# A change to a kernel

A Trainium2 kernel in raw Bass. Each change is traced through the code before it is run; then its result is given, and at the end why.

## The inputs

From the reference program:

~~~python
D_MODEL = 1024
BATCH = 1
SEQ = 512
DEPTH = 2
N_A = DEPTH // 2
N_B = DEPTH - N_A
PLE_DIM = 256
N_HEADS = 16
HEAD_DIM = 64
ROPE_DIM = 32
QK_DIM = HEAD_DIM + ROPE_DIM
Q_LORA = 384
KV_LORA = 256
MIX_WIDTH = N_HEADS * HEAD_DIM
MLA_IN = Q_LORA + KV_LORA + ROPE_DIM + MIX_WIDTH
SB_IN = 2 * MIX_WIDTH
ROPE_THETA = 10000.0
Q_BLOCK = 128
EPS = 1e-6
N_A_LAYERS = DEPTH // 2
N_B_LAYERS = DEPTH - N_A_LAYERS
CHUNK = 128
A_EXPAND = 2
A_WIDTH = A_EXPAND * D_MODEL
A_GROUPS = 16
A_GROUP_DIM = A_WIDTH // A_GROUPS
N_Q_HEADS = D_MODEL // HEAD_DIM
N_KV_HEADS = max(1, N_Q_HEADS // 8)
Q_PER_KV = N_Q_HEADS // N_KV_HEADS
B_WIDTH = N_Q_HEADS * HEAD_DIM
KV_WIDTH = N_KV_HEADS * HEAD_DIM
WINDOW = 128
EPS_2 = 1e-5
_drawn_inputs = setup_inputs
def setup_inputs(seed=0):
    out = dict(first_inputs(seed))
    for name, value in second_inputs(seed + 1).items():
        if name != "x":
            out[name + "_2"] = value
    return out
def setup_inputs(seed=0):
    import zlib
    import numpy as np
    out = dict(_drawn_inputs(seed))
    spreads = {}
    factors = {'mla_ln_g': 8.0,
     'mla_q_norm_g': 8.0,
     'mla_kv_norm_g': 8.0,
     'mla_q_head_g': 8.0,
     'mla_k_head_g': 8.0,
     'kv_ln_g': 8.0,
     'sb_ln_g': 8.0,
     'a_norm_g_2': 8.0,
     'a_ln_g_2': 31.36,
     'a_ln_b_2': 28.855,
     'a_bs_2': 8.0,
     'kv_norm_g_2': 23.258,
     'b_kv_2': 19.404,
     'b_norm_g_2': 21.512,
     'b_bq_2': 8.0,
     'b_sinks_2': 182.264,
     'final_norm_g_2': 20.359}
    for name, (base, spread) in spreads.items():
        noise = np.random.default_rng([zlib.crc32(name.encode()), seed]).standard_normal(out[name].shape)
        drawn = base * np.exp(spread * noise) if base else spread * noise
        out[name] = __import__('jax').numpy.asarray(drawn.astype(out[name].dtype))
    for name, factor in factors.items():
        out[name] = (out[name] * factor).astype(out[name].dtype)
    return out
~~~

## The kernel

This version passes the check below. Parts that the changes do not touch are left out, as marked.

~~~python
import numpy as np
from contextlib import ExitStack
import concourse.bass as bass
from concourse import mybir
F32 = mybir.dt.float32
F32R = mybir.dt.float32r
I32 = mybir.dt.int32
ALU = mybir.AluOpType
ACT = mybir.ActivationFunctionType
AX = mybir.AxisListType
P = 128
T = 512
MB = T // P
D = 1024
KD = D // P
HEADS = 16
PAIRS = HEADS // 2
HD = 64
ROPE = 32
# ... lines 20 to 24 left out
KVW = 256
# ... lines 26 to 30 left out
QRY_COL = [0, 128, 384, 768]
TRI = 1280
PIECES = [([(1, 512, 384), (2, 896, 384)], 512, TRI), ([(0, 0, 512)], 0, 512)]
def constants():
    i = np.arange(P)
    half = ROPE // 2
# ... lines 37 to 54 left out
    at, cols = 0, {}
    for name, a in parts.items():
        cols[name] = (at, at + a.shape[1])
# ... lines 58 to 65 stand in the diff
class Chain:
    def __init__(self, eng, sem):
        self.eng, self.sem, self.n, self.off = eng, sem, 0, 0
    def mark(self, ins):
        ins.then_inc(self.sem, 1)
# ... lines 71 to 85 left out
def build(nc, ctx, ins, out, cols):
    sems = {}
    def S(name):
        if name not in sems:
            sems[name] = ctx.enter_context(nc.semaphore(name))
        return sems[name]
    base = 16512
    at = [base]
# ... lines 94 to 100 left out
    a0h, a0l = keep("a0h", [P, KD, T], F32R), keep("a0l", [P, KD, T], F32R)
    stage = [keep(f"stage{s}", [P, 2, T]) for s in range(4)]
    w_hi = [keep(f"w_hi{s}", [P, 2, T], F32R) for s in range(2)]
    w_lo = [keep(f"w_lo{s}", [P, 2, T], F32R) for s in range(2)]
    SG = at[0]
    sg = keep("sg", [P, KD, T])
    tmp = [keep(f"tmp{s}", [P, T]) for s in range(2)]
    SGM = at[0]
    sgm = [keep(f"sgm{s}", [P, T]) for s in range(2)]
    sq = [keep(f"sq{s}", [P, T]) for s in range(2)]
    acc = keep("acc", [P, T])
    rstd = keep("rstd", [P, T])
# ... lines 113 to 124 left out
    pos_i = keep("pos_i", [MB, P], I32)
# ... lines 126 to 132 stand in the diff
        assert of is not None or off + int(np.prod(shape[1:])) * 4 <= nc.sbuf_usable_end, name
        return nc.alloc_sbuf_tensor_at(name, shape, dt, offset=off)
    ps = [nc.alloc_psum_tensor(f"ps{b}", [P, T], F32) for b in range(8)]
# ... lines 136 to 159 left out
    v_sh = put("v_sh", [P, MB, D], 48)
# ... lines 161 to 171 stand in the diff
    v_pair2 = put("v_pair2", [P, MB, P], 10)
# ... lines 173 to 179 left out
    bs_all = put("bs_all", [P, GROUPS, P], 72)
# ... lines 181 to 194 stand in the diff
    pwT = [put(f"pwT{s}", [P, MB, 256], 24 + 4 * s) for s in range(2)]
    bkv_all, bq_all = put("bkv_all", [P, KVW], 82), put("bq_all", [P, D], 0, of=SGM)
    cos2, sin2 = put("cos2", [P, MB, HD], 83), put("sin2", [P, MB, HD], 84)
    sink = put("sink", [P, HEADS], 85)
    out_tok = put("out_tok", [P, MB, D], 32)
    sm = [0]
    def little(*shape):
        n = int(np.prod(shape))
        v = small[:, sm[0]:sm[0] + n]
        sm[0] += n
        if len(shape) == 2:
            v = v.rearrange("p (a b) -> p a b", b=shape[1])
        if len(shape) == 3:
            v = v.rearrange("p (a b c) -> p a b c", b=shape[1], c=shape[2])
        return v
    lat_ss = little(2 * MB)
    kr_ss = little(MB, 1)
# ... lines 212 to 217 stand in the diff
    nrm = little(MB)
# ... lines 219 to 223 left out
    A0 = [(a0h[:, k, :], a0l[:, k, :]) for k in range(KD)]
    A1 = [(a1h[:, k, :], a1l[:, k, :]) for k in range(KD)]
# ... lines 226 to 231 stand in the diff
        first_item[name] = n_items
        n_items += n
    def items(name, a=0, b=99):
        return [first_item[name] + k for k in range(a, b)]
# ... lines 236 to 242 left out
    def columns(a, b, step=T):
        return [(c, min(step, b - c)) for c in range(a, b, step)]
    IQ, IL = items("latent", 0, 3), items("latent", 3, 5)
    w_in, w_sh, w_sb = ins["mla_w_in"][0], ins["w_kv_shared"], ins["sb_w_in"][0]
    w_g, w_b = ins["a_w_in_2"][0], ins["b_w_in_2"][0]
    LINEARS = [
# ... lines 249 to 262 left out
        Linear("g_v", w_g, 8, columns(GW, 2 * GW), True, A0, items("h_g")),
# ... lines 264 to 273 stand in the diff
               "g_out": ("x_new", 24), "b_out": ("x_new", 32),
               "gate1": ("g_read", 0), "g_v": ("g_read", 8), "g_u": ("g_read", 24), "g_g": ("g_read", 40)}
    group_read = []
    for L in LINEARS:
        lin[L.name] = L
        L.load0, L.group0 = len(loads), n_groups
        L.read, L.read0 = read_by.get(L.name, (L.name + "_read", 0))
# ... lines 281 to 287 stand in the diff
        return ps[4 * ((lin["b_out"].group0 + half) % 2) + m]
    def lat_bank(k):
# ... lines 290 to 295 stand in the diff
    def gain(name, k=0, rows=P):
        c = GAIN[name] + k
# ... lines 298 to 304 stand in the diff
    W_SCORES, W_PROBS, W_OUT, W_Q = (4, 6), 0, 2, 3
    @block.sync
    def _(sp_):
        sp_.dma_start(cst[:, :], ins["consts"][:, 0:ncst]).then_inc(S("cst_in"), 16)
        for m in range(MB):
            sp_.dma_start(x_tok[:, m, :], ins["x"][0, m * P:(m + 1) * P, :]).then_inc(S(f"x_in{m}"), 16)
        def load(r, i=None):
            L, k0, nk, c0, w = loads[r]
            src = L.w[k0 * P:(k0 + nk) * P, :].rearrange("(k p) n -> p k n", p=P)
            turn = 0 if i is None else i * (2 * L.lpg)
# ... lines 315 to 321 stand in the diff
                    for r in range(L.load0, L.load0 + 2 * L.lpg):
# ... lines 323 to 334 left out
    def _(pe):
        def three(bank, wh, wl, mh, ml, start, stop):
            pe.matmul(bank, wh, mh, start=start, stop=False)
            pe.matmul(bank, wh, ml, start=False, stop=False)
            return pe.matmul(bank, wl, mh, start=False, stop=stop)
        def group(L, g, i=None, before={}):
# ... lines 341 to 381 left out
        def linear(name, r=None, before={}, late={}):
            L = lin[name]
            if name in LOOPED:
                with pe.Fori(0, L.n // 2) as i:
                    for g in range(2):
# ... lines 387 to 394 stand in the diff
                t = pe.matmul(bank[:, c + m:c + m + 1], acc[:, m * P:(m + 1) * P], ones[:, 0:1], start=True, stop=True)
            t.then_inc(S("norm_done"), 1)
        def norm(r, G):
            bank = ps[4 * ((G + 1) % 2) + 3]
            def sums():
                if r:
                    pe.wait_ge(S(group_read[G - 1][0]), group_read[G - 1][1])
                token_sums(r, bank, 0)
            def spread():
                pe.wait_ge(S("diag_ok"), r + 1)
                pe.matmul(bank[:, :], ones[:, :], sq[0][:, :], start=True, stop=True).then_inc(S("rstd_done"), 1)
            return {6: sums, 7: spread}
# ... lines 407 to 423 left out
            def do():
                G = lin["q_up"].group0
                pe.wait_ge(S(group_read[G - 2][0]), group_read[G - 2][1])
                for k in range(first, last):
                    if k == 4:
                        pe.wait_ge(S("src_ready"), 1)
                    for m in range(MB):
                        t = pe.transpose(ps[lat_bank(k)][:, m * P:(m + 1) * P], proj[:, m, k * P:(k + 1) * P], ident)
                    t.then_inc(S("lat_T"), 1)
# ... lines 433 to 436 left out
        def to_T(s, ring, sem, bank=7):
# ... lines 438 to 479 left out
        def mla_pair(i, first=False, last=False):
# ... lines 481 to 496 left out
        G = lin["kv_up"].group0
# ... lines 498 to 505 left out
        mla_pair(0, first=True)
# ... lines 507 to 528 left out
        pe.wait_ge(S("pT_a"), HEADS)
# ... lines 530 to 532 left out
        linear("sh_k", 1)
# ... lines 534 to 547 stand in the diff
# ... lines 548 to 568 left out
        def sb_step(h, s, pair, scores=True):
# ... lines 570 to 576 left out
        G = lin["sb_q"].group0
        assert G % 2 == 0
        def first_scores():
            pe.wait_ge(S(group_read[G][0]), group_read[G][1])
            pe.wait_ge(S("kq_ok"), 1)
            pe.wait_ge(S("q_twice"), 1)
            sb_scores(0, KQ0)
        linear("sb_q", late={6: first_scores})
        sb_tails(0, 0)
        read, n = group_read[G + 1]
# ... lines 587 to 611 left out
        with pe.Fori(0, GROUPS // 4) as i:
            for s in range(4):
# ... lines 614 to 617 left out
                for c in range(MB):
                    t = pe.matmul(ps[4 + s][:, c * P:(c + 1) * P], v_ring[s][:, c, :], wsT[:, bass.ds(g, 1), :],
                                  start=c == 0, stop=c == MB - 1, skip_group_check=True)
# ... lines 621 to 644 stand in the diff
                bank, c = ps[W_SCORES[s] + n // 2], (n % 2) * 256
                k0 = max(n - 1, 0) * P
                c += P if n == 0 else 0
                w = (n + 1) * P - k0
                to, ks = bank[:, c:c + w], slice(k0, k0 + w)
# ... lines 650 to 660 left out
        def win_values(h, s, e, first=False):
            pe.wait_ge(S("pwT_ok"), h + 1)
            if not first:
                pe.wait_ge(S("ow_read"), h)
            for j in range(MB):
                n = min(256, T - j * P)
                t = pe.matmul(ps[W_OUT][:, j * P:j * P + n], v_dup[:, e, j, :], pwT[s][:, j, 0:n],
                              start=j == 0, stop=j == MB - 1, skip_group_check=True)
# ... lines 669 to 700 stand in the diff
        linear("b_out", before={1: lambda: win_values(HEADS - 1, 1, 1)})
        for k in range(KD):
            pe.wait_ge(S("fin_ready"), k + 1)
            if k % 4 == 0:
                G = lin["b_out"].group0 + k // 4
# ... lines 706 to 718 left out
    def _(act):
        link = Chain(act, S("act_chain"))
        ahead = [0]
        def split_to(r, i=None):
            while ahead[0] <= r:
                split(ahead[0], i)
                ahead[0] += 1
        def split(r, i=None):
            if r >= len(loads):
                return
            L, k0, nk, c0, w = loads[r]
            turn = 0 if i is None else i
# ... lines 731 to 737 stand in the diff
            if name in ROUND:
                act.wait_ge(S("x_new"), 8 * ROUND[name] + k + 1)
                act.activation(h, xT[:, k, :], ACT.Identity, scale=gain(name, k)).then_inc(S("act_hi"), 1)
# ... lines 741 to 745 left out
        def group_done(L, g, i=None):
            act.wait_ge(S("ring_used"), L.load0 + (g + 1) * L.lpg + (0 if i is None else i * 2 * L.lpg))
        def linear(name, read=None, extra=(), first=None, further=False, near=False):
# ... lines 749 to 787 left out
        def chunk(t, k):
            return t[:, k, :] if isinstance(k, int) else t[:, bass.ds(k, 1), :]
# ... lines 790 to 797 left out
        def normed_rows(t, r):
            def read(L, g, n, bank):
                if g == 0 and n == 0:
                    act.wait_ge(S("nrm_ok"), r + 1)
                act.activation(t[:, n, g * T:(g + 1) * T], bank[:, :], ACT.Identity, scale=nrm[:, n:n + 1]).then_inc(S(L.read), 1)
            return read
# ... lines 804 to 862 left out
        def head_T(h, s, sem, to, g, ok, bank=7):
# ... lines 864 to 871 left out
        def probs(h, s, first=False, between=None):
# ... lines 873 to 883 left out
        def probs_T(h, first=False):
            act.wait_ge(S("pT_done"), h + 1)
# ... lines 886 to 894 stand in the diff
# ... lines 895 to 909 left out
        mla_pair(0, first=True)
# ... lines 911 to 939 left out
        def hi_two(name, t):
            def do():
                hi(first_item[name] + 2 * t)
                hi(first_item[name] + 2 * t + 1)
            return do
# ... lines 945 to 947 left out
        def soft(h, s, first=False):
# ... lines 949 to 962 left out
        def weights(h, s, first=False):
# ... lines 964 to 969 left out
        def sb_values(i, first=False):
# ... lines 971 to 977 left out
        def sb_pair(i, first=False, second_last=False, last=False):
# ... lines 979 to 1006 left out
        sb_pair(0, first=True)
# ... lines 1008 to 1039 left out
        def x_square(r, after=None):
            def read(L, g, n, bank):
# ... lines 1042 to 1045 left out
                if not after:
# ... lines 1047 to 1053 stand in the diff
            if i > 1:
                act.wait_ge(S("w_done"), 2 * i - 2)
            act.activation(q_hi[i % 2][0][:, :], ps[bank][:, :], ACT.Copy, scale=HD ** -0.5).then_inc(S("bq_hi"), 1)
        def win_probs(h, s):
            act.wait_ge(S("wnb_done"), h + 1)
            if not (isinstance(h, int) and h < 2):
                act.wait_ge(S("wT_done"), h - 1)
            for n in range(MB):
                a = P if n == 0 else 0
# ... lines 1063 to 1069 stand in the diff
                act.wait_ge(S("ow_done"), h - 1)
# ... lines 1071 to 1084 stand in the diff
        def keys_and_q():
            for e in range(2):
                act.wait_ge(S("k2_T"), e + 1)
# ... lines 1088 to 1099 stand in the diff
            act.wait_ge(S("fin_T"), 4 * h + 4)
# ... lines 1101 to 1104 left out
    def _(dve):
        link = Chain(dve, S("dve_chain"))
        ahead = [0]
        def split_to(r, i=None):
            while ahead[0] <= r:
                split(ahead[0], i)
                ahead[0] += 1
        def split(r, i=None):
            if r >= len(loads):
# ... lines 1114 to 1120 stand in the diff
            src, h, l = parts(s)
            name, k = item(s)
            if name in ROUND:
                dve.scalar_tensor_tensor(l, xT[:, k, :], gain(name, k), h, ALU.mult, ALU.subtract).then_inc(S("act_lo"), 1)
            else:
                dve.tensor_tensor(l, src, h, ALU.subtract).then_inc(S("act_lo"), 1)
# ... lines 1127 to 1129 left out
        def group_done(L, g, i=None):
            dve.wait_ge(S("ring_used"), L.load0 + (g + 1) * L.lpg + (0 if i is None else i * 2 * L.lpg))
        def linear(name, read=None, extra=(), then=None, first=None, further=False, near=False):
# ... lines 1133 to 1169 left out
        def chunk(t, k):
            return t[:, k, :] if isinstance(k, int) else t[:, bass.ds(k, 1), :]
# ... lines 1172 to 1182 left out
        def norm(r, eps, name):
            def do():
                bank = ps[4 * ((lin[name].group0 + 1) % 2) + 3]
                mean_square(r, eps, bank[:, 0:MB])
                for m in range(MB):
                    t = dve.tensor_scalar(sq[0][:, m * P:(m + 1) * P], ident, nrm[:, m:m + 1], None, ALU.mult)
                t.then_inc(S("diag_ok"), 1)
                dve.wait_ge(S("rstd_done"), r + 1)
                dve.tensor_copy(rstd[:, :], bank[:, :]).then_inc(S("rstd_ok"), 1)
            return do
        def nothing():
            pass
        def normed_to(t, r, scale=None):
            def read(L, g, n, bank):
# ... lines 1197 to 1201 left out
                if scale is None:
                    ins = dve.tensor_tensor(to, bank[:, :], rstd[:, :], ALU.mult)
# ... lines 1204 to 1260 left out
        def normed_rows(t, bias=None):
            def read(L, g, n, bank):
# ... lines 1263 to 1267 left out
                else:
                    ins = dve.scalar_tensor_tensor(to, src, by, bias[:, c:c + w], ALU.mult, ALU.add)
# ... lines 1270 to 1301 left out
        G = lin["kv_up"].n - 1
# ... lines 1303 to 1318 left out
        def normalize(h):
            for r, j in enumerate(reversed(range(MB))):
                dve.wait_ge(S("exp_done"), MB * h + (r + 1))
                link(dve.reciprocal(rsum[:, j:j + 1], ssum[:, j:j + 1]))
                at = slice(QRY_COL[j], QRY_COL[j] + (j + 1) * P)
                dve.tensor_scalar(pr[:, at], pr[:, at], rsum[:, j:j + 1], None, ALU.mult).then_inc(S("p_ready"), 1)
        def probs_T(h, first=False):
            dve.wait_ge(S("pT_done"), h + 1)
            if not first:
# ... lines 1328 to 1339 stand in the diff
        def mla_pair(i, first=False):
# ... lines 1341 to 1355 left out
        mla_pair(0, first=True)
# ... lines 1357 to 1389 left out
        def rest_of_layer(l, r, after, meanwhile=nothing):
# ... lines 1391 to 1397 left out
        def lo_two(name, t):
            def do():
                for k in (2 * t, 2 * t + 1):
                    lo(first_item[name] + k)
            return do
# ... lines 1403 to 1406 left out
        def soft(h, s, first=False):
# ... lines 1408 to 1417 left out
        def sb_pair(i, first=False, second=False):
# ... lines 1419 to 1429 left out
        sb_pair(0, first=True)
# ... lines 1431 to 1458 left out
            def do():
                dve.wait_ge(S("bn_ok"), 1)
                dve.tensor_scalar(v_g[:, :, m, :], v_g[:, :, m, :], bn_mv[:, m, 0:1], bn_rs[:, m:m + 1], ALU.subtract, ALU.mult)\
                   .then_inc(S("v_n"), 1)
# ... lines 1463 to 1475 left out
                dve.tensor_tensor(chunk(yl, k), tmp[s][:, :], chunk(yh, k), ALU.subtract).then_inc(S("act_lo"), 1)
# ... lines 1477 to 1487 left out
        def add_x(r, after=None):
# ... lines 1489 to 1499 left out
# ... lines 1500 to 1522 stand in the diff
                for s in range(2):
                    rows = head_rows(s, True)
                    dve.tensor_tensor(k_hl[s][rows, e, :], ps[W_SCORES[1] + e][rows, :], k_hl[1 - s][rows, e, :], ALU.subtract)\
                       .then_inc(S("k2_lo"), 1)
        def win_q_lo(i, bank=W_Q):
            dve.wait_ge(S("bq_hi"), i + 1)
            if i > 1:
# ... lines 1530 to 1561 stand in the diff
# ... lines 1562 to 1566 left out
    def _(pool):
        link = Chain(pool, S("pool_chain"))
# ... lines 1569 to 1583 left out
        def chunk(t, k):
            return t[:, k, :] if isinstance(k, int) else t[:, bass.ds(k, 1), :]
# ... lines 1586 to 1602 left out
        def mla_head(h, s, first=False):
# ... lines 1604 to 1628 left out
# ... lines 1629 to 1635 stand in the diff
# ... lines 1636 to 1641 left out
# ... lines 1642 to 1653 stand in the diff
            for s in range(2):
# ... lines 1655 to 1678 left out
        pool.dma_start(bq_all[:, :], ins["b_bq_2"][0].partition_broadcast(P)).then_inc(S("rows2_in"), 16)
        pool.dma_start(sink[:, :], ins["b_sinks_2"][0].partition_broadcast(P)).then_inc(S("sink_in"), 16)
        for t, name in ((cos2, "cos2"), (sin2, "sin2")):
# ... lines 1682 to 1689 stand in the diff
            pool.tensor_tensor(r, src, table(cos2, 0, HD), ALU.mult)
# ... lines 1691 to 1715 stand in the diff
            for s in range(2):
                link(pool.tensor_copy(both[1][head_rows(s), :], both[0][head_rows(1), :]))
# ... lines 1718 to 1745 stand in the diff
# ... lines 1746 to 1748 left out
def kernel(**inputs):
# ... lines 1750 to 1760 left out
    ins = {name: nc.dram_tensor(f"in_{name}", a.shape, mybir.dt.from_np(a.dtype), kind="ExternalInput").ap() for name, a in arrays.items()}
# ... lines 1762 to 1765 left out
~~~

## The check

Each version is built for the chip and then run in the instruction-level simulator with its race detector on. The run must end, and the outputs must be finite and agree with the reference within bounds. A version can fail by a data race, a semaphore race, a deadlock, NaN or inf, wrong values, a read of memory that it has not written, or a refusal by the build. The simulator fills memory that was never written with NaN and refuses most reads of bytes that still belong to an earlier tile.

## Change 1, to the kernel above

~~~diff
--- before.py
+++ after.py
@@ -58,8 +58,8 @@
         at += a.shape[1]
     return np.ascontiguousarray(np.concatenate(list(parts.values()), 1).astype(np.float32)), cols
 class Linear:
-    def __init__(self, name, w, kt, groups, token_major, acts, items):
-        self.name, self.w, self.kt, self.groups, self.token_major = name, w, kt, groups, token_major
+    def __init__(self, name, w, kt, groups, token_major, acts, items, by_tile=False):
+        self.name, self.w, self.kt, self.groups, self.token_major, self.by_tile = name, w, kt, groups, token_major, by_tile
         self.acts, self.items = acts, items
         self.n = len(groups)
         self.lpg = (kt + 1) // 2
@@ -126,7 +126,7 @@
     pos_f = keep("pos_f", [MB, P])
     pos = keep("pos", [P, MB])
     small = keep("small", [P, 640])
-    assert at[0] % 32 == 0
+    at[0] = (at[0] + 63) // 64 * 64
     R2 = at[0]
     def put(name, shape, kb, dt=F32, of=None):
         off = (R2 if of is None else of) + int(kb * 1024)
@@ -161,11 +161,11 @@
     qT_sb = put("qT_sb", [P, KD, T], 64)
     k_both = [put(f"k_both{s}", [P, T], 12 + 2 * s, F32R) for s in range(2)]
     q_both = [put(f"q_both{s}", [P, T], 28 + 2 * s, F32R) for s in range(2)]
-    q_low = put("q_low", [P, T], 26, F32R)
+    q_low = [put("q_low", [P, T], 26, F32R), nc.alloc_sbuf_tensor_at("q_low1", [P, T], F32R, offset=SGM - 2048)]
     KQ = k_both, q_both, q_low
     k_both0 = [put(f"k_both0{s}", [P, T], 2 * s, F32R, of=SGM) for s in range(2)]
     q_both0 = [put(f"q_both0{s}", [P, T], 4 + 2 * s, F32R, of=SGM) for s in range(2)]
-    q_low0 = put("q_low0", [P, T], 8, F32R, of=SGM)
+    q_low0 = [put("q_low0", [P, T], 8, F32R, of=SGM), q_low[1]]
     KQ0 = k_both0, q_both0, q_low0
     def head_rows(s, other=False):
         return slice(HD * (s ^ other), HD * (s ^ other) + HD)
@@ -181,14 +181,16 @@
     v_ring = [put(f"v_ring{s}", [P, MB, P], 80 + 2 * s) for s in range(2)] + [put(f"v_ring{2 + s}", [P, MB, P], 2 * s, of=SGM) for s in range(2)]
     ln_g, ln_b = put("ln_g", [P, GW], 0, of=SG), put("ln_b", [P, GW], 8, of=SG)
     yh, yl = put("yh", [P, GROUPS, T], 32, F32R), put("yl", [P, GROUPS, T], 0, F32R)
-    bq_tok = put("bq_tok", [P, MB, D], 32)
+    bq_tok = put("bq_tok", [P, PAIRS, MB, P], 32)
+    o_bh, o_bl = put("o_bh", [P, KD, T], 0, F32R), put("o_bl", [P, KD, T], 32, F32R)
     bkv_tok = put("bkv_tok", [P, MB, KVW], 0)
     k_dup = put("k_dup", [P, MB, 2, 2 * HD], 4)
     k_hl = [put(f"k_hl{s}", [P, 2, T], 48 + 4 * s, F32R) for s in range(2)]
     k_hz = [put(f"k_hz{s}", [P, 2, T], 56 + 4 * s, F32R) for s in range(2)]
-    v_dup = put("v_dup", [P, 2, MB, P], 8)
-    bqr = put("bqr", [P, MB, P], 12)
-    bq_t = put("bq_t", [P, MB, P], 14)
+    v_dup = put("v_dup", [P, 2, MB, P], 76)
+    bqr = put("bqr", [P, MB, P], 80)
+    k_r = put("k_r", [P, MB, P], 16)
+    bq_t = put("bq_t", [P, MB, P], 8, of=SGM)
     q_hi = [[put(f"q_hi{b}{s}", [P, T], 64 + 4 * b + 2 * s, F32R) for s in range(2)] for b in range(2)]
     q_lo = [put(f"q_lo{b}", [P, T], 72 + 2 * b, F32R) for b in range(2)]
     pw = [put(f"pw{s}", [P, MB, 256], 16 + 4 * s) for s in range(2)]
@@ -212,6 +214,8 @@
     q_ss, k_ss = little(HEADS, MB), little(HEADS, MB)
     mx, nb, ssum, rsum, esink = little(MB), little(MB), little(MB), little(MB), little(MB)
     nb_w, ssum_w, es_w = ([little(MB) for _ in range(2)] for _ in range(3))
+    neg_sink = little(HEADS)
+    mx_w = [little(MB) for _ in range(2)]
     bn_st = little(MB, 4, 6)
     bn_mv = little(MB, 2)
     bn_rs = little(MB)
@@ -226,6 +230,7 @@
     CQ = [(cqh[:, k, :], cql[:, k, :]) for k in range(5)]
     PT_ = [(pTh[:, k, :], pTl[:, k, :]) for k in range(2)]
     Y = [(yh[:, k, :], yl[:, k, :]) for k in range(GROUPS)]
+    OB = [(o_bh[:, k, :], o_bl[:, k, :]) for k in range(KD)]
     first_item, n_items = {}, 0
     for name, n in (("h_mla", 8), ("latent", 5), ("o_mla", 8), ("p0", 2), ("x0", 8), ("h_kv", 8), ("h_sb", 8), ("o_sb", 8),
                     ("p1", 2), ("x1", 8), ("h_g", 8), ("y", 16), ("h_bq", 8), ("h_bkv", 8), ("o_b", 8)):
@@ -264,10 +269,11 @@
         Linear("g_u", w_g, 8, columns(0, GW), False, A0, items("h_g")),
         Linear("g_g", w_g, 8, columns(2 * GW, 3 * GW), False, A0, items("h_g")),
         Linear("g_out", ins["a_w_out_2"][0], 16, columns(0, D), False, Y, items("y")),
-        Linear("b_q", w_b, 8, columns(0, D), True, A0, items("h_bq")),
+        Linear("b_q0", w_b, 8, columns(0, T), True, A0, items("h_bq")),
         Linear("b_kv", ins["w_kv_2"], 8, columns(0, KVW), True, A1, items("h_bkv")),
-        Linear("b_gate", w_b, 8, columns(D, 2 * D), False, A0, items("h_bq")),
-        Linear("b_out", ins["b_w_out_2"][0], 8, columns(0, D), False, A0, items("o_b")),
+        Linear("b_q1", w_b, 8, columns(T, D), True, A0, items("h_bq")),
+        Linear("b_gate", w_b, 8, columns(D, 2 * D), False, A0, items("h_bq"), by_tile=True),
+        Linear("b_out", ins["b_w_out_2"][0], 8, columns(0, D), False, OB, items("o_b")),
     ]
     lin, loads, n_groups = {}, [], 0
     read_by = {"out0": ("src_ready", source(first_item["x0"]) - 1), "out1": ("src_ready", source(first_item["x1"]) - 1),
@@ -281,7 +287,10 @@
         for g, (c0, w) in enumerate(L.groups):
             group_read.append((L.read, L.read0 + 4 * (g + 1)))
             for k0 in range(0, L.kt, 2):
-                loads.append((L, k0, min(2, L.kt - k0), c0, w))
+                if L.by_tile:
+                    loads.append((L, 0, L.kt, c0 + k0 // 2 * P, P))
+                else:
+                    loads.append((L, k0, min(2, L.kt - k0), c0, w))
         n_groups += L.n
     LOOPED = ("g_g",)
     def result_bank(m, half):
@@ -290,6 +299,10 @@
         return 4 * (lin["q_up"].group0 % 2) + k % 4
     def end_load(name):
         return lin[name].load0 + lin[name].lpg * lin[name].n
+    def slab(t, L, nk, w):
+        if L.by_tile:
+            return t[:, :, :].rearrange("p k (n c) -> p (k n) c", c=P)
+        return t[:, 0:nk, 0:w]
     loaded = [S(f"loaded{s}") for s in range(4)]
     block = ctx.enter_context(nc.Block())
     GAIN = {"h_mla": 0, "h_kv": 8, "h_sb": 16, "h_g": 24, "h_bkv": 32, "h_bq": 40, "final": 48, "latent": 56, "q": 61, "k": 62}
@@ -298,7 +311,7 @@
         return gains[0:rows, c:c + 1]
     def parts(s):
         for name, bufs in (("h_mla", A0), ("latent", CQ), ("o_mla", A0), ("p0", PT_), ("x0", A1), ("h_kv", A0), ("h_sb", A1), ("o_sb", A0),
-                           ("p1", PT_), ("x1", A1), ("h_g", A0), ("y", Y), ("h_bkv", A1), ("h_bq", A0), ("o_b", A0)):
+                           ("p1", PT_), ("x1", A1), ("h_g", A0), ("y", Y), ("h_bkv", A1), ("h_bq", A0), ("o_b", OB)):
             k = s - first_item[name]
             if 0 <= k < len(bufs):
                 return (xT[:, k, :] if name in ("x0", "x1") else tmp[s % 2][:, :]), *bufs[k]
@@ -315,7 +328,7 @@
             if r >= 4:
                 sp_.wait_ge(S("lo_ready"), turn + (r - 3))
             src = src[:, :, c0:c0 + w] if i is None else src[:, :, bass.ds(i * (2 * T) + c0, w)]
-            sp_.dma_start(stage[r % 4][:, 0:nk, 0:w], src).then_inc(loaded[r % 4], 16)
+            sp_.dma_start(slab(stage[r % 4], L, nk, w), src).then_inc(loaded[r % 4], 16)
         for L in LINEARS:
             if L.name in LOOPED:
                 with sp_.Fori(0, L.n // 2) as i:
@@ -387,8 +400,8 @@
                         group(L, g, i)
             else:
                 for g in range(L.n):
-                    group(L, g, before=late if g == L.n - 1 else {} if g else before if r is None else norm(r, L.group0))
-        norm_bank = {lin[name].group0 + 1: r + 1 for r, name in enumerate(("mla_cq", "sh_k", "g_v", "b_q"))}
+                    group(L, g, before={**((before if r is None else norm(r, L.group0)) if g == 0 else {}), **(late if g == L.n - 1 else {})})
+        norm_bank = {lin[name].group0 + 1: r + 1 for r, name in enumerate(("mla_cq", "sh_k", "g_v", "b_q0"))}
         def token_sums(r, bank, c):
             pe.wait_ge(S("acc_done"), 7 * (r + 1))
             for m in range(MB):
@@ -534,14 +547,14 @@
         linear("sh_v")
         linear("sb_gate")
         def sb_scores(s, kq):
-            kb, qb, ql = kq[0][s], kq[1][s], kq[2]
+            kb, qb, ql = kq[0][s], kq[1][s], kq[2][s]
             for j in reversed(range(MB)):
                 b, c = KEY_BANK[j]
                 n = T - j * P
                 bank = ps[3 * s + b]
                 kk, qq = slice(j * P, (j + 1) * P), slice(j * P, T)
                 pe.matmul(bank[:, c:c + n], kb[:, kk], qb[:, qq], start=j != 2, stop=False, skip_group_check=True)
-                pe.matmul(bank[:, c:c + n], kb[head_rows(s), kk], ql[head_rows(s), qq], start=False, stop=False, skip_group_check=True)
+                pe.matmul(bank[:, c:c + n], kb[:, kk], ql[:, qq], start=False, stop=False, skip_group_check=True)
                 t = pe.matmul(bank[:, c:c + P], ident_r[:, :], strict_r[:, :], start=False, stop=False, skip_group_check=True)
                 if j < 2:
                     t.then_inc(S("z_done"), 1)
@@ -621,24 +634,23 @@
                 t.then_inc(S("sv_free"), 1)
         linear("g_g")
         linear("g_out")
-        linear("b_q", 3)
+        linear("b_q0", 3)
         linear("b_kv")
-        G = lin["b_gate"].group0
-        assert G % 2 == 1
+        G = lin["b_q1"].group0
+        assert G % 2 == 0
         def keys_and_q():
-            pe.wait_ge(S(group_read[G][0]), group_read[G][1])
-            pe.wait_ge(S("kv_dup"), 4)
+            pe.wait_ge(S(group_read[G - 1][0]), group_read[G - 1][1])
+            pe.wait_ge(S("k_dup"), 2)
             for e in range(2):
                 for m in range(MB):
                     t = pe.transpose(ps[W_SCORES[1] + e][:, m * P:(m + 1) * P], k_dup[:, m, e, :], ident)
                 t.then_inc(S("k2_T"), 1)
             win_q(0, W_SCORES[0] + 1)
-        def first_scores():
-            pe.wait_ge(S("k2_lo"), 4)
-            pe.wait_ge(S("k2_z"), 2)
-            win_scores(0, 0, 0)
         def win_scores(h, s, e):
             i = h // 2
+            if h < 2:
+                pe.wait_ge(S("k2_lo"), 4)
+                pe.wait_ge(S("k2_z"), 2)
             pe.wait_ge(S("bq_dup"), i + 1)
             pe.wait_ge(S("bq_lo"), i + 1)
             for n in range(MB):
@@ -669,32 +681,56 @@
             t.then_inc(S("ow_done"), 1)
         def win_q(i, bank=W_Q):
             pe.wait_ge(S("bq_ok"), i + 1)
-            if i > 0:
-                pe.wait_ge(S("bq_hi"), i)
-                pe.wait_ge(S("bq_lo"), i)
+            if i > 1:
+                pe.wait_ge(S("b_gate_read"), i - 1)
             for m in range(MB):
                 t = pe.transpose(ps[bank][:, m * P:(m + 1) * P], bqr[:, m, :], ident)
             t.then_inc(S("bqT_done"), 1)
+        def gate_tile(j, a, b):
+            L = lin["b_gate"]
+            r = L.load0 + j
+            if a == 0:
+                pe.wait_ge(S("lo_ready"), r + 1)
+                if 0 < j < PAIRS - 1:
+                    pe.wait_ge(S("bq_hi"), j + 2)
+                    pe.wait_ge(S("bq_lo"), j + 2)
+                pe.wait_ge(S("b_gate_read"), j)
+            wh, wl = slab(w_hi[r % 2], L, KD, P), slab(w_lo[r % 2], L, KD, P)
+            for k in range(a, b):
+                mm = three(ps[W_Q][:, :], wh[:, k, :], wl[:, k, :], *L.acts[k], k == 0, k == KD - 1)
+            if b == KD:
+                mm.then_inc(S("ring_used"), 1)
         def win_step(h):
             i, s = h // 2, h % 2
-            if s == 0 and i + 2 < PAIRS:
-                win_q(i + 2)
+            gate = i + 1 < PAIRS
             if h + 2 < HEADS:
                 pe.wait_ge(S("wexp_done"), h + 1)
                 win_scores(h + 2, s, (h + 2) // 8)
+            if s == 0 and i + 2 < PAIRS:
+                win_q(i + 2)
+            if s and gate:
+                gate_tile(i + 1, 2, 5)
             if h > 0:
                 win_values(h - 1, 1 - s, (h - 1) // 8, first=h == 1)
             else:
-                pe.wait_ge(S(read), n)
+                pe.wait_ge(S("b_q1_read"), 4)
+                pe.wait_ge(S("kv_dup"), 2)
                 pe.wait_ge(S("bq_hi"), 2)
                 pe.wait_ge(S("bq_lo"), 2)
+            if s and gate:
+                gate_tile(i + 1, 5, KD)
             pe.wait_ge(S("pw_ok"), h + 1)
             win_probs_T(s)
-        linear("b_gate", late={4: keys_and_q, 7: first_scores})
-        win_scores(1, 1, 0)
-        read, n = group_read[G + 1]
-        pe.wait_ge(S(read), n - 3)
+            if s == 0 and gate:
+                gate_tile(i + 1, 0, 2)
+        linear("b_q1", late={5: keys_and_q})
+        for h in range(2):
+            win_scores(h, h, 0)
+        pe.wait_ge(S("b_q1_read"), 1)
+        gate_tile(0, 0, 4)
+        pe.wait_ge(S("b_q1_read"), 2)
         win_q(1, W_PROBS)
+        gate_tile(0, 4, KD)
         for h in range(HEADS):
             win_step(h)
         pe.wait_ge(S("wexp_done"), HEADS)
@@ -731,7 +767,7 @@
             act.wait_ge(loaded[r % 4], 16 * (r // 4 + 1) + turn * 32)
             if r >= 2:
                 act.wait_ge(S("ring_used"), r - 1 + turn * 8)
-            act.activation(w_hi[r % 2][:, 0:nk, 0:w], stage[r % 4][:, 0:nk, 0:w], ACT.Copy).then_inc(S("hi_ready"), 1)
+            act.activation(slab(w_hi[r % 2], L, nk, w), slab(stage[r % 4], L, nk, w), ACT.Copy).then_inc(S("hi_ready"), 1)
         def hi(s):
             src, h, _ = parts(s)
             name, k = item(s)
@@ -886,9 +922,9 @@
             if not first:
                 act.wait_ge(S("o_done"), h)
             act.activation(prT[:, 0:T], ps[3][:, :], ACT.Copy).then_inc(S("pT_a"), 1)
-        def o_hi(pair, buf, sem, name):
+        def o_hi(pair, buf, sem, name, t=tmp[0]):
             act.wait_ge(S(sem), 2 * pair + 2)
-            act.activation(chunk(buf, pair), tmp[0][:, :], ACT.Copy).then_inc(S("act_hi"), 1)
+            act.activation(chunk(buf, pair), t[:, :], ACT.Copy).then_inc(S("act_hi"), 1)
         def mla_pair(i, first=False, last=False):
             a, b = 2 * i, 2 * i + 1
             probs(a, 0, first, lambda: head_T(b, 1, "qT_done", qT, "q", "qT_ok"))
@@ -1047,7 +1083,7 @@
                     act.activation(sg[:, k, :], xT[:, k, :], ACT.Identity, scale=gain("final", k)).then_inc(S("fin_ready"), 1)
             return read
         linear("g_out", x_square(3, "h_bq"), further=True)
-        linear("b_q", None, [nothing] * 3 + [hi_two("h_bkv", t) for t in range(4)])
+        linear("b_q0", None, [hi_two("h_bkv", t) for t in range(4)])
         linear("b_kv")
         def win_q(i, bank=W_Q):
             act.wait_ge(S("bqT_done"), i + 1)
@@ -1063,7 +1099,7 @@
                 c = (n % 2) * 256
                 act.activation(pw[s][:, n, a:256], ps[W_SCORES[s] + n // 2][:, c + a:c + 256], ACT.Exp, bias=nb_w[s][:, n:n + 1],
                                accum_out=ssum_w[s][:, n:n + 1])
-            act.activation(es_w[s], es_w[s], ACT.Exp).then_inc(S("wexp_done"), 1)
+            act.activation(es_w[s], nb_w[s], ACT.Exp, bias=sink[:, h:h + 1]).then_inc(S("wexp_done"), 1)
         def win_probs_T(h, s):
             act.wait_ge(S("wT_done"), h + 1)
             if not (isinstance(h, int) and h < 2):
@@ -1071,14 +1107,21 @@
             flat = pwT[s][:, :, :].rearrange("p j c -> p (j c)")
             act.activation(flat[:, 0:T], ps[W_PROBS][:, :], ACT.Copy)
             act.activation(flat[:, T:T + 384], ps[W_PROBS + 1][:, 0:384], ACT.Copy).then_inc(S("pwT_ok"), 1)
+        def gate_tanh(j):
+            act.wait_ge(S("b_gate_read"), j + 1)
+            if j > 1:
+                act.wait_ge(S("sg_ready"), 2 * PAIRS + j - 1)
+            act.activation(sgm[j % 2][:, :], sg[:, j, :], ACT.Tanh).then_inc(S("tanh_ok"), 1)
         def win_pair(i):
             a, b = 2 * i, 2 * i + 1
             win_probs(b, 1)
             if i + 2 < PAIRS:
                 win_q(i + 2)
+            gate_tanh(i)
             win_probs_T(a, 0)
             if i > 0:
-                o_hi(i - 1, a0h, "ow_read", "o_b")
+                o_hi(i - 1, o_bh, "ow_read", "o_b", tmp[(i - 1) % 2])
+            split_to(lin["b_gate"].load0 + i + 2)
             if i < PAIRS - 1:
                 win_probs(a + 2, 0)
             win_probs_T(b, 1)
@@ -1088,12 +1131,13 @@
                 for s in range(2):
                     act.activation(k_hl[s][:, e, :], ps[W_SCORES[1] + e][:, :], ACT.Copy).then_inc(S("k2_hi"), 1)
             win_q(0, bank=W_SCORES[0] + 1)
-        linear("b_gate", silu_gate, [nothing] * 6 + [keys_and_q, lambda: win_probs(0, 0)], near=True, first=lambda: win_q(1, bank=W_PROBS))
-        act.preload_act_table_set("exp_and_others")
+        linear("b_q1", None, [nothing, nothing, keys_and_q, lambda: act.preload_act_table_set("exp_and_others")], near=True)
+        win_probs(0, 0)
+        win_q(1, bank=W_PROBS)
+        split_to(lin["b_gate"].load0 + 1)
         for i in range(PAIRS):
             win_pair(i)
-        split_to(lin["b_out"].load0 + 1)
-        o_hi(PAIRS - 1, a0h, "ow_read", "o_b")
+        o_hi(PAIRS - 1, o_bh, "ow_read", "o_b", tmp[(PAIRS - 1) % 2])
         linear("b_out", x_square(4))
         act.wait_ge(S("nrm_ok"), 5)
         for h in range(2):
@@ -1114,7 +1158,7 @@
                 return
             L, k0, nk, c0, w = loads[r]
             dve.wait_ge(S("hi_ready"), r + 1 + (0 if i is None else 8 * i))
-            dve.tensor_tensor(w_lo[r % 2][:, 0:nk, 0:w], stage[r % 4][:, 0:nk, 0:w], w_hi[r % 2][:, 0:nk, 0:w], ALU.subtract)\
+            dve.tensor_tensor(slab(w_lo[r % 2], L, nk, w), slab(stage[r % 4], L, nk, w), slab(w_hi[r % 2], L, nk, w), ALU.subtract)\
                .then_inc(S("lo_ready"), 1)
         def lo(s):
             dve.wait_ge(S("act_hi"), s + 1)
@@ -1328,12 +1372,12 @@
                 dve.wait_ge(S("o_done"), h)
             dve.tensor_copy(prT[:, T:T + 384], ps[4][:, 0:384])
             dve.tensor_copy(prT[:, T + 384:TRI], ps[5][:, 0:384]).then_inc(S("pT_b"), 1)
-        def o_gate(h, s, pair, bank, done, read, name):
+        def o_gate(h, s, pair, bank, done, read, name, t=tmp[0], lag=0):
             dve.wait_ge(S(done), h + 1)
-            dve.wait_ge(S("act_lo"), pair + first_item[name])
+            dve.wait_ge(S("act_lo"), pair + (first_item[name] - lag))
             rows = slice(HD * s, HD * s + HD)
             g = sg[rows, pair, :] if isinstance(pair, int) else sg[rows, bass.ds(pair, 1), :]
-            dve.tensor_tensor(tmp[0][rows, :], bank[rows, :], g, ALU.mult).then_inc(S(read), 1)
+            dve.tensor_tensor(t[rows, :], bank[rows, :], g, ALU.mult).then_inc(S(read), 1)
         def o_lo(pair, h, l, name):
             dve.wait_ge(S("act_hi"), pair + (first_item[name] + 1))
             dve.tensor_tensor(chunk(l, pair), tmp[0][:, :], chunk(h, pair), ALU.subtract).then_inc(S("act_lo"), 1)
@@ -1500,23 +1544,30 @@
         lo(first_item["h_bq"] + KD - 1)
         add_square(3, KD - 1)
         dve.wait_ge(S("rows2_in"), 32)
-        linear("b_q", normed_rows(bq_tok, bq_all), [nothing, nothing, norm(3, 1e-5, "b_q")] + [lo_two("h_bkv", t) for t in range(4)])
+        def q_rows(L, g, n, bank):
+            c = L.groups[g][0]
+            dve.scalar_tensor_tensor(bq_tok[:, c // P:c // P + 4, n, :], bank[:, :].rearrange("p (i d) -> p i d", i=4), nrm[:, n:n + 1],
+                                     bq_all[:, c:c + T].rearrange("p (i d) -> p i d", i=4), ALU.mult, ALU.add).then_inc(S(L.read), 1)
+        def lo_four(name, a, b):
+            def do():
+                for k in range(a, b):
+                    lo(first_item[name] + k)
+            return do
+        linear("b_q0", q_rows, [lo_four("h_bkv", 0, 2), lo_four("h_bkv", 2, 4), norm(3, 1e-5, "b_q0"), lo_four("h_bkv", 4, 8)])
         linear("b_kv", normed_rows(bkv_tok, bkv_all))
         def win_maxima(h, s):
             dve.wait_ge(S("w_done"), h + 1)
-            dve.tensor_reduce(mx[:, 0:1], ps[W_SCORES[s]][:, P:256], AX.X, ALU.max)
-            dve.tensor_reduce(mx[:, 1:2], ps[W_SCORES[s]][:, 256:512], AX.X, ALU.max)
-            link(dve.tensor_reduce(mx[:, 2:4], ps[W_SCORES[s] + 1][:, :].rearrange("p (n c) -> p n c", n=2), AX.X, ALU.max))
-            link(dve.tensor_scalar(nb_w[s], mx, (sink[:, h:h + 1] if isinstance(h, int) else sink[:, bass.ds(h, 1)]), -1.0, ALU.max, ALU.mult))
-            dve.tensor_scalar(es_w[s], nb_w[s], (sink[:, h:h + 1] if isinstance(h, int) else sink[:, bass.ds(h, 1)]), None, ALU.add).then_inc(S("wnb_done"), 1)
+            dve.tensor_reduce(mx_w[s][:, 0:1], ps[W_SCORES[s]][:, P:256], AX.X, ALU.max)
+            dve.tensor_reduce(mx_w[s][:, 1:2], ps[W_SCORES[s]][:, 256:512], AX.X, ALU.max)
+            link(dve.tensor_reduce(mx_w[s][:, 2:4], ps[W_SCORES[s] + 1][:, :].rearrange("p (n c) -> p n c", n=2), AX.X, ALU.max))
+            dve.scalar_tensor_tensor(nb_w[s], mx_w[s], -1.0, neg_sink[:, h:h + 1].to_broadcast([P, MB]), ALU.mult, ALU.min).then_inc(S("wnb_done"), 1)
         def win_normalize(h, s):
             dve.wait_ge(S("wexp_done"), h + 1)
             link(dve.tensor_tensor(ssum_w[s], ssum_w[s], es_w[s], ALU.add))
             link(dve.reciprocal(ssum_w[s], ssum_w[s]))
-            for n in range(MB):
-                a = P if n == 0 else 0
-                t = dve.tensor_scalar(pw[s][:, n, a:256], pw[s][:, n, a:256], ssum_w[s][:, n:n + 1], None, ALU.mult)
-            t.then_inc(S("pw_ok"), 1)
+            dve.tensor_scalar(pw[s][:, 0, P:256], pw[s][:, 0, P:256], ssum_w[s][:, 0:1], None, ALU.mult)
+            by = ssum_w[s][:, 1:MB].rearrange("p (n o) -> p n o", o=1).to_broadcast([P, MB - 1, 256])
+            dve.tensor_tensor(pw[s][:, 1:MB, :], pw[s][:, 1:MB, :], by, ALU.mult).then_inc(S("pw_ok"), 1)
         def keys_lo():
             for e in range(2):
                 dve.wait_ge(S("k2_hi"), 2 * e + 2)
@@ -1530,32 +1581,50 @@
                 dve.wait_ge(S("w_done"), 2 * i - 2)
             dve.scalar_tensor_tensor(q_lo[i % 2][:, :], ps[bank][:, :], HD ** -0.5, q_hi[i % 2][0][:, :], ALU.mult, ALU.subtract)\
                .then_inc(S("bq_lo"), 1)
+        def gate_read(j):
+            dve.wait_ge(S("ring_used"), lin["b_gate"].load0 + j + 1)
+            dve.scalar_tensor_tensor(sg[:, j, :], ps[W_Q][:, :], 0.5, rstd[:, :], ALU.mult, ALU.mult).then_inc(S("b_gate_read"), 1)
+        def win_out(h):
+            i = h // 2
+            dve.wait_ge(S("sg_ready"), 2 * PAIRS + i + 1)
+            o_gate(h, h % 2, i, ps[W_OUT], "ow_done", "ow_read", "o_b", tmp[i % 2], 1)
         def win_pair(i):
             a, b = 2 * i, 2 * i + 1
             win_normalize(a, 0)
+            if i < PAIRS - 1:
+                win_maxima(a + 2, 0)
             if i + 2 < PAIRS:
                 win_q_lo(i + 2)
-            if i < PAIRS - 1:
-                win_maxima(a + 2, 0)
             if i > 0:
-                o_gate(a - 1, 1, i - 1, ps[W_OUT], "ow_done", "ow_read", "o_b")
+                win_out(a - 1)
             win_normalize(b, 1)
             if i < PAIRS - 1:
                 win_maxima(b + 2, 1)
-            if i == 0:
-                dve.wait_ge(S("sg_ready"), 24)
-            o_gate(a, 0, i, ps[W_OUT], "ow_done", "ow_read", "o_b")
+            split_to(lin["b_gate"].load0 + i + 2)
+            win_out(a)
+            if i + 1 < PAIRS:
+                gate_read(i + 1)
         def keys_and_q():
             keys_lo()
             win_q_lo(0, W_SCORES[0] + 1)
         dve.wait_ge(S("sink_in"), 16)
-        linear("b_gate", normed_to(sg, 3), [nothing] * 6 + [keys_and_q, lambda: win_maxima(0, 0)], near=True)
+        dve.tensor_scalar(neg_sink, sink[:, :], -1.0, None, ALU.mult).then_inc(S("sink_ok"), 1)
+        linear("b_q1", None, [nothing, nothing, keys_and_q], near=True)
+        L = lin["b_q1"]
+        group_done(L, 0)
+        dve.wait_ge(S("sink_ok"), 1)
+        for n in (3, 0):
+            q_rows(L, 0, n, ps[n])
+        win_maxima(0, 0)
+        for n in (1, 2):
+            q_rows(L, 0, n, ps[n])
+        win_maxima(1, 1)
         win_q_lo(1, W_PROBS)
-        win_maxima(1, 1)
+        split_to(lin["b_gate"].load0 + 1)
+        gate_read(0)
         for i in range(PAIRS):
             win_pair(i)
-        split_to(lin["b_out"].load0 + 1)
-        o_gate(HEADS - 1, 1, PAIRS - 1, ps[W_OUT], "ow_done", "ow_read", "o_b")
+        win_out(HEADS - 1)
         linear("b_out", add_x(4))
         mean_square(4, 1e-5, result_bank(3, 1)[:, T - MB:T])
         for h in range(2):
@@ -1629,7 +1698,7 @@
         root(nrm, MB, "nrm_in", 2, "nrm_ok")
         pool.wait_ge(S("x_new"), 16)
         def kq_parts(pair, s, kq):
-            kb, qb, ql = kq[0][s], kq[1][s], kq[2]
+            kb, qb, ql = kq[0][s], kq[1][s], kq[2][s]
             def of_pair(t, cs=slice(0, T)):
                 return t[head_rows(s), pair, cs] if isinstance(pair, int) else t[head_rows(s), bass.ds(pair, 1), cs]
             for t, h in ((kT_sh, kb), (qT_sb, qb)):
@@ -1642,12 +1711,17 @@
             last.then_inc(S("kq_ok"), 1)
         pool.wait_ge(S("sh_k_read"), 8)
         pool.wait_ge(S("sb_q_read"), 4)
+        def no_low(t, s):
+            link(pool.memset(t[head_rows(s, True), :].bitcast(F32), 0.0))
         for s in range(2):
+            no_low(q_low0[s], s)
             kq_parts(0, s, KQ0)
+            pool.wait_ge(S("kq_ok"), s + 1)
         pool.wait_ge(S("ring_used"), end_load("sb_q"))
-        for s in range(2):
-            kq_parts(1, s, KQ)
+        no_low(q_low[0], 0)
+        kq_parts(1, 0, KQ)
         pool.wait_ge(S("z_done"), 4)
+        kq_parts(1, 1, KQ)
         extra_input(1)
         with pool.Fori(2, PAIRS) as i:
             link.begin(i, 2, 2)
@@ -1682,8 +1756,8 @@
             pool.dma_start(t[:, :, :].rearrange("p m d -> p (m d)"), ins["consts"][:, cols[name][0]:cols[name][1]])\
                 .then_inc(S("rot_in"), 16)
         root(nrm, MB, "nrm_in", 4, "nrm_ok")
-        def rotate_pair(src):
-            r = bqr[:, :, :].rearrange("p m (e d) -> p m e d", e=2)
+        def rotate_pair(src, to=bqr):
+            r = to[:, :, :].rearrange("p m (e d) -> p m e d", e=2)
             t = bq_t[:, :, :].rearrange("p m (e d) -> p m e d", e=2)
             def table(x, a, b):
                 return x[:, :, a:b].unsqueeze(2).to_broadcast([P, MB, 2, b - a])
@@ -1691,25 +1765,14 @@
             pool.tensor_tensor(t[:, :, :, 0:32], src[:, :, :, 32:HD], table(sin2, 0, 32), ALU.mult)
             link(pool.tensor_tensor(t[:, :, :, 32:HD], src[:, :, :, 0:32], table(sin2, 32, HD), ALU.mult))
             return r, t
-        pool.wait_ge(S("rot_in"), 32)
-        pool.wait_ge(S("b_kv_read"), 4)
-        r, t = rotate_pair(bkv_tok[:, :, 0:P].rearrange("p m (e d) -> p m e d", e=2))
-        for half in range(2):
-            pool.tensor_tensor(k_dup[:, :, :, half * HD:(half + 1) * HD], r, t, ALU.add).then_inc(S("kv_dup"), 1)
-        for half in range(2):
-            pool.tensor_copy(v_dup[:, :, :, half * HD:(half + 1) * HD].rearrange("p e m d -> p m e d"),
-                             bkv_tok[:, :, P:KVW].rearrange("p m (e d) -> p m e d", e=2))\
-                .then_inc(S("kv_dup"), 1)
-        pool.wait_ge(S("kv_dup"), 4)
-        pool.wait_ge(S("b_q_read"), 8)
         def win_rotate(i):
             if i > 0:
                 pool.wait_ge(S("bqT_done"), i)
-            r, t = rotate_pair(bq_tok[:, :, i * P:(i + 1) * P].rearrange("p m (e d) -> p m e d", e=2))
+            r, t = rotate_pair(bq_tok[:, i, :, :].rearrange("p m (e d) -> p m e d", e=2))
             pool.tensor_tensor(bqr[:, :, :], bqr[:, :, :], bq_t[:, :, :], ALU.add).then_inc(S("bq_ok"), 1)
+            pool.wait_ge(S("bq_ok"), i + 1)
         def win_q_twice(i):
             both = q_hi[i % 2]
-            pool.wait_ge(S("bq_ok"), i + 1)
             pool.wait_ge(S("bq_hi"), i + 1)
             if i > 1:
                 pool.wait_ge(S("w_done"), 2 * i - 2)
@@ -1718,28 +1781,47 @@
             pool.wait_ge(S("bq_lo"), i + 1)
             pool.tensor_copy(both[0][head_rows(1), :], both[0][head_rows(0), :]).then_inc(S("bq_dup"), 1)
             pool.wait_ge(S("bq_dup"), i + 1)
+        def gate_silu(j):
+            pool.wait_ge(S("tanh_ok"), j + 1)
+            link(pool.tensor_scalar(sgm[j % 2][:, :], sgm[j % 2][:, :], 1.0, None, ALU.add))
+            pool.tensor_tensor(sg[:, j, :], sgm[j % 2][:, :], sg[:, j, :], ALU.mult).then_inc(S("sg_ready"), 1)
         def win_o_lo(i):
             pool.wait_ge(S("act_hi"), i + (first_item["o_b"] + 1))
-            pool.tensor_tensor(chunk(a0l, i), tmp[0][:, :], chunk(a0h, i), ALU.subtract).then_inc(S("act_lo"), 1)
+            pool.wait_ge(S("bq_ok"), i + 1)
+            pool.tensor_tensor(o_bl[:, i, :], tmp[i % 2][:, :], o_bh[:, i, :], ALU.subtract).then_inc(S("act_lo"), 1)
             pool.wait_ge(S("act_lo"), i + (first_item["o_b"] + 1))
+        pool.wait_ge(S("rot_in"), 32)
+        pool.wait_ge(S("b_q0_read"), 4)
+        win_rotate(0)
         for s in range(2):
             link(pool.memset(k_hz[s][head_rows(s, True), :, :].bitcast(F32), 0.0))
-        win_rotate(0)
-        pool.wait_ge(S("bq_ok"), 1)
+        pool.wait_ge(S("b_kv_read"), 4)
+        r, t = rotate_pair(bkv_tok[:, :, 0:P].rearrange("p m (e d) -> p m e d", e=2), k_r)
+        for half in range(2):
+            pool.tensor_tensor(k_dup[:, :, :, half * HD:(half + 1) * HD], r, t, ALU.add).then_inc(S("k_dup"), 1)
+        for half in range(2):
+            pool.tensor_copy(v_dup[:, :, :, half * HD:(half + 1) * HD].rearrange("p e m d -> p m e d"),
+                             bkv_tok[:, :, P:KVW].rearrange("p m (e d) -> p m e d", e=2))\
+                .then_inc(S("kv_dup"), 1)
+        pool.wait_ge(S("kv_dup"), 2)
+        win_rotate(1)
         pool.wait_ge(S("k2_hi"), 4)
         for s in range(2):
             pool.tensor_copy(k_hz[s][head_rows(s), :, :], k_hl[s][head_rows(s), :, :]).then_inc(S("k2_z"), 1)
             pool.wait_ge(S("k2_z"), s + 1)
-        for i in range(2):
-            win_q_twice(i)
-            win_rotate(i + 1)
+        win_q_twice(0)
+        win_q_twice(1)
+        win_rotate(2)
         for i in range(PAIRS):
+            if i + 2 < PAIRS:
+                win_q_twice(i + 2)
+            gate_silu(i)
+            if i + 3 < PAIRS:
+                if i + 3 == 4:
+                    pool.wait_ge(S("b_q1_read"), 4)
+                win_rotate(i + 3)
             if i > 0:
                 win_o_lo(i - 1)
-            if i + 2 < PAIRS:
-                win_q_twice(i + 2)
-            if i + 3 < PAIRS:
-                win_rotate(i + 3)
         win_o_lo(PAIRS - 1)
         root(nrm, MB, "nrm_in", 5, "nrm_ok")
 _INS = ["x", "p", "positions", "mla_w_in", "mla_w_q_up", "mla_w_kv_up", "mla_q_head_g", "mla_k_head_g", "mla_w_out", "w_kv_shared",
~~~

### Trace

1. The hunks, in order.
- `Linear` gains `by_tile`; `R2` is rounded up to 64.
- `q_low` becomes two buffers; `q_low1` sits at `SGM - 2048`, the bytes of `tmp[1]`.
- `bq_tok` becomes pair-major; `o_bh` at 0–16, `o_bl` at 32–48, `v_dup` at 76, `bqr` at 80, `k_r` at 16, `bq_t` at SGM+8 (on `acc`).
- `neg_sink`, `mx_w`, `OB` are new; `b_q` splits into `b_q0`, `b_q1` around `b_kv`; `b_gate` loads by tile through `slab`.
- PE: the low-part `sb_scores` matmul uses all rows; `gate_tile` accumulates in `ps[W_Q]`; new semaphores `k_dup`, `b_q1_read`.
- ACT: sink exp with bias, `gate_tanh`, `o_hi` from `tmp[i % 2]`.
- DVE: `q_rows`, `gate_read`, `win_out`, broadcast normalise.
- Pool: `no_low`, `gate_silu`, reordered rotations, `win_o_lo` into `o_bl`.

2. Banks. The old order was `b_q` (2 groups), `b_kv`, `b_gate` odd, so `b_q` started even. Now `b_q0` is even (banks 0–3), `b_kv` odd (4–7), `b_q1` even (0–3), matching `G % 2 == 0` and `q_rows(L, 0, n, ps[n])`. `b_gate` still counts two groups, so `b_out` starts odd as before.

3. `keys_and_q` on PE waits `b_kv_read` 4 before transposing into banks 6, 7 and 5. `win_scores(0)` writes banks 4, 5 after `bq_dup` 1 and `bq_lo` 1, which cover both readers of bank 5. `win_scores(1)` writes 6, 7 after `k2_lo` 4, itself after `k2_hi`. DVE reads rows in order 3, 0, 1, 2: `b_q1_read` 1 frees bank 3 for `gate_tile(0, 0, 4)`. `win_q(1, W_PROBS)` writes bank 2 after `b_q1_read` 2, which frees banks 3 and 0 only. Is bank 2 still unread? `win_q(1)` also waits `bq_ok` 2, which comes from Pool `win_rotate(1)`, and that waits `bqT_done` 1 and `kv_dup` 2, nothing from `b_q1_read`. `q_rows(L, 0, 2, ps[2])` is the fourth increment.

4. The suspicion of step 3 depends on the constant. `W_SCORES, W_PROBS, W_OUT, W_Q = (4, 6), 0, 2, 3` gives `W_PROBS` = 0 and `W_OUT` = 2. Step 3 misread it: `win_q(1)` writes bank 0, read as the second row block, so `b_q1_read` 2 is exact. Banks 1 and 2 are first written by `win_probs_T(0)` and `win_values(0)`, after the `b_q1_read` 4 wait in `win_step(0)`, which also waits `bq_hi` 2 and `bq_lo` 2 for bank 0.

5. Bank 3 is shared by q and gate. PE order: `gate_tile(0)`, `win_q(2)` (step 0, waits `b_gate_read` 1), `gate_tile(1, 0, 2)` (waits `bq_hi` 3, `bq_lo` 3, `b_gate_read` 1), rest in step 1, `win_q(3)` waits `b_gate_read` 2. Last: `win_q(7)` in step 10 waits 6; `gate_tile(6)` waits `bq_hi` 8, the total of eight `win_q`; `gate_tile(7)` waits `b_gate_read` 7. Each hand-over is covered. `b_out` group 1 uses banks 0–3; its group waits are left out.

6. Cycles. `win_q(2)` needs DVE `gate_read(0)`, placed before the pair loop and needing only `gate_tile(0)`, and Pool `win_rotate(2)`, after `win_q_twice(1)`. DVE `win_out(0)` needs `sg_ready` 17: Pool runs `win_q_twice(2)` (needs `w_done` 2, `bq_hi` 3, `bq_lo` 3, all earlier) then `gate_silu(0)` after ACT `gate_tanh(0)`. The old wait of 24 for eight chunks gives base 16, equal to `2 * PAIRS`. `split_to(load0 + 2)` on ACT waits `ring_used` load0+1, given by `gate_tile(0)`. In pair 1, `load0 + 3` needs `gate_tile(1)` done in step 1. DVE `win_out(1)` waits `act_lo` base−1; `win_out(4)` waits base+1, Pool `win_o_lo(0)` in iteration 1 after `win_rotate(4)`, which needs `bqT_done` 4 from step 2. `gate_tanh(2)` needs `sg_ready` 17. In pair 7 the split reaches load0+9, `b_out`'s second load, needing `gate_tile(7)` from step 13. No wait points backwards.

7. `tmp[i % 2]`: pair i writes after `act_lo` base+i−1, meaning `win_o_lo(i − 2)` finished, and that waited `act_hi` of the same pair. Both earlier readers are done.

8. `o_bl[:, i]` covers KiB 32+2i to 34+2i, exactly `bq_tok[:, i]`. The reader `win_rotate(i)` completed under `bq_ok` i+1, which also follows the DVE write. `o_bh[:, 0:2]` overlays `bkv_tok` (0–4), `o_bh[:, 2:4]` overlays `k_dup` (4–8): ACT writes after `ow_read`, behind PE's `kv_dup` 2 wait and the `k2_T` transposes.

9. `v_dup` 76–80 clears `q_lo` (72–76); `bqr` 80–82 stops at `bkv_all`. `k_r` 16–18 lies under `pw[0]`. Pool reads it in the `k_dup` adds; ACT writes `pw[0]` after `k2_T`, which follows `k_dup` 2. `bq_t` lies on `acc`: PE's `token_sums` read it before `norm(3)`, and `b_q0_read` 4 follows. `win_rotate(1)` rewrites `bq_t` after `kv_dup` 2 only, while the `k_dup` adds read it earlier, ahead of the two `kv_dup` copies. The Trainium skill, GPSIMD Engine Reference, has each core start the next instruction as soon as it finishes its share, on its own partitions, so this write after read is likely ordered on the chip. The `bq_ok` wait inside `win_rotate(0)` orders the key rotation.

10. `sgm` lies under `bq_all` (SGM+0 to 4). `gate_tanh(0)` writes after `b_gate_read` 1, incremented on DVE after all four `q_rows`. `gate_tanh(j)` reuses its slot after `gate_silu(j − 2)`.

11. Values. `sg` = x/2; (tanh(x/2)+1)·x/2 = x·sigmoid(x). `min(-mx, -sink)` = −max(mx, sink); `exp(nb + sink)` matches the old sink term. The Trainium skill, ScalarE: Activation LUTs, puts tanh in `exp_and_others`. `neg_sink` is guarded by `sink_ok`. `small` grows by 24 columns; the total cannot be formed. `slab` maps [P, 2, 512] to [P, 8, 128], and tile j = 4g + k0/2 covers column c0 + 128·(k0/2).

12. `q_low1`. `no_low` zeroes the other head's rows before `kq_parts`, linked; the full-row matmul then adds zero there. Both `q_low0[1]` and `q_low[1]` are this buffer, so `kq_parts(1, 1, KQ)` moved behind `z_done` 4, two heads of two increments. It shares bytes with `tmp[1]`; earlier users finish before `sb_q_read` 4 as far as printed, while `extra_input(1)` and the SB loop's use of `tmp` are left out. If `extra_input(1)` writes `tmp[1]`, the zero rows are lost.

13. Weighing. No certain fault appears in printed lines. The riskiest new accesses are the shared bank 3, closed by `pe.wait_ge(S("b_gate_read"), i - 1)` and the `bq_hi`/`bq_lo` waits at `j + 2`, and `q_low1` on `tmp[1]`, whose remaining users are unprinted. A race there would be the likeliest failure; the forecast is a pass.

Verdict before the run: it passes the check (chance of passing: 62 in 100).

### Result

The version passed the check. It also gave the right result on a Trainium2 chip.

## Why change 1 passed

A near version failed with a data race:

~~~text
RaceCondition: Single-core race (core 0)
WRITE(small_82) without proper synchronization with prior op READ(small_82) which is DVE instruction #1045, but this WRITE is only synchronized with DVE instructions through #1044.
Prior Instruction I-10874 : DVE TensorScalarPtr wait:S[dve_chain]>=222 out=[dt.float32@small_82_set+160:[[640, 128], [1, 4]]] in=[dt.float32@small_82_set+140:[[640, 128], [1, 4]], -1, dt.float32@small_82_set+184:[[640, 128], [0, 4]]] op0=AluOpType.mult reverse0=False op1=AluOpType.min reverse1=False apply_transpose=False is_tensor_scalar_addr=False is_scalar_tensor_tensor=True is_tensor_tensor_scan=False negate_second_output=False  update:S[wnb_done]++1
[cut]
~~~

From that version to this one:

~~~diff
--- before.py
+++ after.py
@@ -216,4 +216,5 @@
     nb_w, ssum_w, es_w = ([little(MB) for _ in range(2)] for _ in range(3))
     neg_sink = little(HEADS)
+    mx_w = [little(MB) for _ in range(2)]
     bn_st = little(MB, 4, 6)
     bn_mv = little(MB, 2)
@@ -1557,8 +1558,8 @@
         def win_maxima(h, s):
             dve.wait_ge(S("w_done"), h + 1)
-            dve.tensor_reduce(mx[:, 0:1], ps[W_SCORES[s]][:, P:256], AX.X, ALU.max)
-            dve.tensor_reduce(mx[:, 1:2], ps[W_SCORES[s]][:, 256:512], AX.X, ALU.max)
-            link(dve.tensor_reduce(mx[:, 2:4], ps[W_SCORES[s] + 1][:, :].rearrange("p (n c) -> p n c", n=2), AX.X, ALU.max))
-            dve.scalar_tensor_tensor(nb_w[s], mx, -1.0, neg_sink[:, h:h + 1].to_broadcast([P, MB]), ALU.mult, ALU.min).then_inc(S("wnb_done"), 1)
+            dve.tensor_reduce(mx_w[s][:, 0:1], ps[W_SCORES[s]][:, P:256], AX.X, ALU.max)
+            dve.tensor_reduce(mx_w[s][:, 1:2], ps[W_SCORES[s]][:, 256:512], AX.X, ALU.max)
+            link(dve.tensor_reduce(mx_w[s][:, 2:4], ps[W_SCORES[s] + 1][:, :].rearrange("p (n c) -> p n c", n=2), AX.X, ALU.max))
+            dve.scalar_tensor_tensor(nb_w[s], mx_w[s], -1.0, neg_sink[:, h:h + 1].to_broadcast([P, MB]), ALU.mult, ALU.min).then_inc(S("wnb_done"), 1)
         def win_normalize(h, s):
             dve.wait_ge(S("wexp_done"), h + 1)
~~~

The tightest spot is `win_maxima` on DVE. The old code ended its read of `mx` with `link(dve.tensor_scalar(nb_w[s], mx, ...))`, and that `link` ordered the read before the next head's reduces. The change fuses the step into one `scalar_tensor_tensor` that signals only `wnb_done`, and DVE never waits on `wnb_done` directly.

The near version kept the single `mx`. Its message names the read: I-10874, mult then min, updating `wnb_done`, DVE #1045, with the write synchronized only through #1044. The write is cut from the message. The offsets in `small` place the read: 140 is `mx`, 160 is `nb_w[0]` and 184 is `neg_sink[:, 0]`, so it belongs to `win_maxima(0, 0)`. The next write to those bytes in the code is the `tensor_reduce` into `mx[:, 0:1]` in `win_maxima(1, 1)`, which waits only on `w_done`.

`mx_w = [little(MB) for _ in range(2)]` closes it. Head 1 writes `mx_w[1]`. Slot s is rewritten by `win_maxima(h + 2, s)` only after `win_normalize(h, s)` passes `dve.wait_ge(S("wexp_done"), h + 1)`, and ACT increments that only after `act.wait_ge(S("wnb_done"), h + 1)`.

The rule drawn from the message: on DVE, a write after an earlier instruction's read needs a semaphore path or an explicit drain. The Trainium skill, VectorE: DVE Perf Modes, measures the read-after-write case only. The near version on a chip: not run.

The trace in hindsight. Steps 4 to 8 decided it, closing bank 3, `tmp[i % 2]` and `o_bl`. The trace listed `mx_w` but never tested it, which is where the near version raced. Step 3 is false at "writes bank 2": `W_PROBS` is 0, as step 4 corrected. Step 9 is false at "after `kv_dup` 2 only": `win_rotate(1)` also waits `bqT_done` 1, which PE gives in `keys_and_q` after `pe.wait_ge(S("k_dup"), 2)`, so a semaphore path, not Pool order alone, covers the `bq_t` rewrite. Steps 5, 11 and 12 rested on left-out lines: the `b_out` group waits, the `small` total, and `extra_input(1)` against `q_low1`. The simulator pass and the correct chip result settle those doubts for the runs shown.

To carry over. When a change drops a `link` from an instruction that reads a scratch buffer, find the next write to that buffer on the same engine and trace a semaphore path from the read to it; with two slots, check that the wait before each slot's reuse covers the read.
